# A change to a kernel

A Trainium2 kernel in raw Bass. Each change is traced through the code before it is run; then its result is given, and at the end why.

## The inputs

From the reference program:

~~~python
D_MODEL = 1024
BATCH = 1
SEQ = 512
DEPTH = 2
CHUNK = 64
N_B_LAYERS = DEPTH // 2
N_A_LAYERS = DEPTH - N_B_LAYERS
SSM_EXPAND = 2
SSM_D_INNER = SSM_EXPAND * D_MODEL
SSM_HEAD_DIM = 64
SSM_HEADS = SSM_D_INNER // SSM_HEAD_DIM
SSM_GROUPS = 8
SSM_HEADS_PER_GROUP = SSM_HEADS // SSM_GROUPS
SSM_STATE = 128
SSM_CONV = 4
SSM_CONV_DIM = SSM_D_INNER + 2 * SSM_GROUPS * SSM_STATE
SSM_IN_DIM = 2 * SSM_D_INNER + 2 * SSM_GROUPS * SSM_STATE + SSM_HEADS
SSD_CHUNK = CHUNK
DT_MIN = 0.001
DT_MAX = 0.1
DIFF_HEAD_DIM = 64
DIFF_V_DIM = 2 * DIFF_HEAD_DIM
DIFF_HEADS = D_MODEL // DIFF_V_DIM
DIFF_WIDTH = DIFF_HEADS * DIFF_V_DIM
KV_DIM = DIFF_HEADS * 2 * DIFF_HEAD_DIM + DIFF_WIDTH
Q_BLOCK = 128
ALIBI_MAX_EXP = 8.0
EPS = 1e-5
DEPTH_2 = 1
N_META = 16
D_MIX = D_MODEL
D_POOL = D_MIX // 4
POOL_WINDOWS = (2, 4, 8, 16)
POOL_GROUPS = len(POOL_WINDOWS)
POOL_GW = D_POOL // POOL_GROUPS
D_CONV = D_MIX // 4
CONV_K = 31
D_RNN = D_MIX - D_POOL - D_CONV
RG_HEADS = 8
def setup_inputs(seed=0):
    out = dict(first_inputs(seed))
    for name, value in second_inputs(seed + 1).items():
        if name != "x":
            out[name + "_2"] = value
    return out
def setup_inputs(seed=0):
    import zlib
    import numpy as np
    out = dict(_drawn_inputs(seed))
    spreads = {}
    factors = {'a_conv_b': 4.003,
     'kv_norm_g': 2.69,
     'b_norm_g': 2.713,
     'b_sub_g': 3.797,
     'convb_dw_b_2': 5.932,
     'convb_ln_g_2': 3.73,
     'convb_ln_b_2': 8.0,
     'rg_b_a_2': 62.382,
     'rg_b_x_2': 36.152}
    for name, (base, spread) in spreads.items():
        noise = np.random.default_rng([zlib.crc32(name.encode()), seed]).standard_normal(out[name].shape)
        drawn = base * np.exp(spread * noise) if base else spread * noise
        out[name] = __import__('jax').numpy.asarray(drawn.astype(out[name].dtype))
    for name, factor in factors.items():
        out[name] = (out[name] * factor).astype(out[name].dtype)
    return out
~~~

## The kernel

This version passes the check below. Parts that the changes do not touch are left out, as marked.

~~~python
import math
from contextlib import ExitStack
import concourse.bass as bass
from concourse import mybir
ALU = mybir.AluOpType
ACT = mybir.ActivationFunctionType
AX = mybir.AxisListType
F32 = mybir.dt.float32
F32R = mybir.dt.float32r
P = 128
D = 1024
KT = D // P
# ... lines 13 to 23 left out
LAMBDA_INIT = 0.8 - 0.6 * math.exp(-0.3)
DW_K = 31
POOL_PAD = 16
U_DT = 0
U_MAMBA = 1
U_WOUT = U_MAMBA + 6 * GROUPS
U_ATT = U_WOUT + 16
U_BOUT = U_ATT + 4 * HEADS
# ... lines 32 to 46 stand in the diff
M_BOUT = M_ATT + 4 * HEADS
M_IN2 = M_BOUT + 16
M_OUT2 = M_IN2 + 14
M_MLP = M_OUT2 + 8
M_DOWN = M_MLP + UP_PLAIN
C_GROUP = 0
GW = 24
C_ANORM = C_GROUP + GW * GROUPS
# ... lines 55 to 62 left out
C_DWW = C_PSC + 2
# ... lines 64 to 66 left out
C_RGW = C_LNB + 2
# ... lines 68 to 78 left out
class Lin:
    def __init__(self, c, k=0, reg=None):
        self.c, self.k, self.reg = c, k, reg
    def __add__(self, n):
        return Lin(self.c + n, self.k, self.reg)
    def __sub__(self, n):
        return self + (-n)
    def __mul__(self, n):
        return Lin(self.c * n, self.k * n, self.reg)
    @property
    def half(self):
        assert self.k % 2 == 0
        return Lin(self.c // 2, self.k // 2, self.reg)
    @property
    def par(self):
        assert self.k % 2 == 0
        return self.c % 2
    @property
    def v(self):
        return self.c if self.reg is None or self.k == 0 else self.reg * self.k + self.c
# ... lines 99 to 117 left out
def ds(at, n):
    return bass.ds(at, n) if not isinstance(at, int) else slice(at, at + n)
TOKENS2 = [(0, 128), (128, 128), (256, 128), (384, 128), (512, META)]
LOG1P_TERMS = 7
def build(nc, t):
    with ExitStack() as ctx:
# ... lines 124 to 128 left out
        a_hi = sb("a_hi", [P, KT, T2], F32R)
        a_lo = sb("a_lo", [P, KT, T2], F32R)
# ... lines 131 to 148 left out
        ARENA = 14248
        arena_at = -(-nc.sbuf_base // 32) * 32
        arena = sb("arena", [P, ARENA])
# ... lines 152 to 154 left out
        def place(*shape, at=None):
            at = top[0] if at is None else at
            n = math.prod(shape)
            top[0] = at + n
            assert top[0] <= ARENA, top[0]
            v = arena[:, at:at + n]
# ... lines 161 to 168 left out
        decay_in = place(HPG, NT, P, at=0)
# ... lines 170 to 185 left out
        gsq = place(2, SEQ, at=MIX)
        yoff = place(2, SEQ - P, at=MIX)
        x_tok = place(NT, D, at=0)
        dts = [place(SEQ, at=DTS + SEQ * i) for i in range(8)]
# ... lines 190 to 192 left out
        sq = place(2, T2, at=0)
# ... lines 194 to 196 left out
        asc = place(2 * P * 10, at=0)
        awt = place(10, P)
        aq = place(2, SEQ, at=KT * T2)
# ... lines 200 to 212 left out
        rr = place(T2, at=0)
# ... lines 214 to 225 left out
        def over(name, at, words, dt=F32R, base=None):
            return nc.alloc_sbuf_tensor_at(name, [P, words], dt, offset=(arena_at if base is None else base) + 4 * at)
        def blocks_of(v):
            return v.rearrange("p (k m) -> p k m", m=P)
        sum_pr = arena[:, 0:1024].rearrange("p (k a m) -> p k a m", k=4, a=2)
        sum_q = blocks_of(arena[:, 1024:1536])
        sum_u = blocks_of(mixw[:, 1024:1536])
        keep_m5 = arena[:, 1536:1792]
        keep_u2 = mixw[:, 1536:1792]
        fts = [arena[:, 1792 + 1024 * i:2816 + 1024 * i].rearrange("p (a b) -> p a b", a=2) for i in range(2)]
        pair_raw = (arena[:, 9984:12032].rearrange("p (k a m) -> p k a m", k=KT, a=2),
                    w_raw.rearrange("p u k m -> p (u k m)").rearrange("p (k a m) -> p k a m", k=KT, a=2))
# ... lines 238 to 244 stand in the diff
        t_lo = [a_lo[:, 0:4, 256:512]] + [of_four(over(f"t{i}_lo", 4864 + 2048 * (i - 2), 1024)[:, :]) for i in (2, 3, 4)]
        def slots(a, q, w):
            a = a[:, :].rearrange("p (h k m) -> p h k m", h=2, k=4)
            return {"A": a, "Q": blocks_of(q[:, :]),
                    "PR": w[:, 1, :, :].rearrange("p (k a) m -> p k a m", a=2),
                    "U": w[:, 0, 0:4, :], "D": w[:, 0, 4:8, :]}
        s_hi = slots(over("pair_hi", 12032, 1024), over("q_hi", 0, 512, base=mixw_at), w_hi)
        s_lo = slots(over("pair_lo", 13056, 1024), over("q_lo", 512, 512, base=mixw_at), w_lo)
        top[0] = 6 * T2 + 2 * SEQ
        osb = place(NT, D)
        gout = place(D)
        scratch = place(NT, SEQ)
        S = {}
# ... lines 258 to 276 left out
        for name, before in (("w_raw0", "x_in0"), ("w_raw1", "x_in1"), ("w_sum", "xw_ready"), ("w_hi", "mexp_ready"),
                             ("w_lo", "bt_ready"), ("w_pe", "tpx_ready"), ("w_kept", "dec_ready"), ("w_relu", "gsd_ready"),
                             ("w_added", "s_ready"), ("t_sum", "u_ready"), ("t_hi", "gsr_ready"), ("half_read", "st_ready"),
# ... lines 280 to 301 left out
        for half in range(2):
            for i in range(PAIRS[half]):
                q = PAIR0[half] + i
                raw_count[q] = 1 + sum(raw_count.get((j, i % 2), 0) for j in range(q))
                raw_count[q, i % 2] = 1
                if i:
                    for name, p in (("M1", q), ("M4", q - 1), ("M6", q), ("M2", q), ("M5", q), ("M7", q), ("M3", q)):
                        pe_count[name, p] = len(pe_count) + 1
                else:
                    for name in ("M1", "M5", "M6", "M2", "M7", "M3"):
                        pe_count[name, q] = len(pe_count) + 1
            pe_count["M4", q] = len(pe_count) + 1
        LO_ORDER = ("Q", "A", "PR", "U", "D")
        def on_pe(name, q):
            return S["w_pe"], USED + pe_count[name, q]
        def on_raw(q):
            return S[f"w_raw{(q - PAIR0[q >= PAIR0[1]]) % 2}"], 16 + 16 * raw_count[q]
        def on_sum(name, q):
            return S["w_sum"], USED + 3 * q + 1 + ("PR", "Q", "U").index(name)
        def on_hi(name, q):
            return S["w_hi"], USED + 5 * q + 1 + LO_ORDER.index(name)
        def on_lo(name, q):
            return S["w_lo"], USED + 5 * q + 1 + LO_ORDER.index(name)
        def on_kept(name, q):
            return S["w_kept"], USED + 3 * q + 1 + ("M1", "U2", "M5").index(name)
        def on_relu(name, q):
            return S["w_relu"], USED + 2 * q + 1 + ("C11", "C21").index(name)
        def on_added(name, q):
            return S["w_added"], USED + 2 * q + 1 + ("C22", "C12").index(name)
        def raw_of(q):
            return pair_raw[(q - PAIR0[q >= PAIR0[1]]) % 2].rearrange("p (h k) a m -> p h k a m", h=2)
# ... lines 333 to 342 left out
        def _(sp):
            def load(u, w, k0, col):
                if u.reg is not None or u.c >= 2:
                    sp.wait_ge(S["lo_ready"], (u - 1).v)
                src = w.rearrange("(k p) m -> p k m", p=P)[:, k0:k0 + KT, ds(col.v, P)]
                sp.dma_start(w_raw[:, u.par, :, :], src).then_inc(S[f"raw{u.par}"], 16)
# ... lines 349 to 351 left out
            sp.dma_start(ident, t["consts"][:, K_ID:K_ID + P]).then_inc(S["con_in"], 16)
            for i in range(4):
                if i == 1:
                    load(Lin(U_MAMBA), t["a_w_in"], 0, ssd_cols(Lin(0))[0])
                if i == 3:
                    sp.dma_start(wdt, t["w_dt"]).then_inc(S["raw0"], 16)
                sp.dma_start(x_tok[:, :, 256 * i:256 * i + 256], t["x"].rearrange("(t p) d -> p t d", p=P)
# ... lines 359 to 361 left out
            with sp.Fori(0, 3) as i:
# ... lines 363 to 367 left out
            with sp.Fori(0, 2) as i:
# ... lines 369 to 371 left out
            def head(n):
# ... lines 373 to 375 left out
                for j in (q, *v) if q < v[0] else (*v, q):
                    if j == q:
                        load(u + q, t["b_w_in"], 0, n * P)
                    elif odd_head(n):
                        load(u + j, t["b_w_in"], 0, (n + (j - 3)) * P + D)
                    else:
                        load_values(u + j, j - v[0], n * P + D)
            def load_values(u, part, col):
                sp.wait_ge(S["lo_ready"], (u - 1).v)
                src = t["w_kv"].rearrange("(k p) m -> p k m", p=P)[:, 4 * part:4 * part + 4, ds(col.v, 2 * P)]
                sp.dma_start(value_block(w_raw, u), src).then_inc(S[f"raw{u.par}"], 16)
            head(Lin(0))
            head(Lin(1))
            with sp.Fori(0, 3) as i:
                head(Lin(2, 2, i))
                head(Lin(3, 2, i))
            for half in range(2):
                for p in range(4):
                    u = Lin(U_BOUT + 4 * half + p)
                    sp.wait_ge(S["lo_ready"], u.c - 1)
                    sp.dma_start(w_raw[:, u.par, :, :].rearrange("p (k a) m -> p k (a m)", a=2),
                                 t["b_w_out"].rearrange("(k p) m -> p k m", p=P)
                                 [:, 4 * half:4 * half + 4, 2 * P * p:2 * P * p + 2 * P]).then_inc(S[f"raw{u.par}"], 16)
            for n, c in enumerate(IN2_TILES):
                if n >= 12:
                    sp.wait_ge(S["unit_done"], U_IN2 + n - 1)
                load(Lin(U_IN2 + n), t["w_in_2"], 0, Lin(c * P))
            sp.wait_ge(S["unit_done"], U_OUT2 - 1)
            load(Lin(U_OUT2), t["w_out_2"], 0, Lin(0))
            sp.wait_ge(S["unit_done"], U_OUT2)
            load(Lin(U_OUT2 + 1), t["w_out_2"], 0, Lin(P))
            sp.wait_ge(S["unit_done"], U_OUT2 + 1)
            load(Lin(U_OUT2 + 2), t["w_out_2"], 0, Lin(2 * P))
            load(Lin(U_OUT2 + 3), t["w_out_2"], 0, Lin(3 * P))
            with sp.Fori(0, 2) as i:
                for m in (Lin(4, 2, i), Lin(5, 2, i)):
                    load(m + U_OUT2, t["w_out_2"], 0, m * P)
            def load_pair(q):
                i = q - PAIR0[q >= PAIR0[1]]
                src = t["w_up_2"].rearrange("(k p) m -> p k m", p=P)
                c0 = P * (UP_PLAIN + 2 * q if q < PAIR0[1] else 16 + 2 * i)
                sp.dma_start(pair_raw[i % 2].rearrange("p k a m -> p k (a m)"), src[:, :, c0:c0 + 2 * P]
                             ).then_inc(on_raw(q)[0], 16)
            def load_pairs(qs):
                for q in qs:
                    sp.wait_ge(*on_lo("D", q - 2))
                    load_pair(q)
            for m in range(UP_PLAIN):
                load(Lin(U_MLP + m), t["w_up_2"], 0, Lin(m * P))
# ... lines 425 to 442 stand in the diff
                sp.dma_start(wide_block(w_raw, u), t["w_down_2"].rearrange("(k p) m -> p k m", p=P)
                             [:, 16 + 2 * (n % 8):18 + 2 * (n % 8), SEQ * (n // 8):SEQ * (n // 8) + SEQ]
                             ).then_inc(S[f"raw{u.par}"], 16)
            for i in range(NT):
                for f, ready, n in ((0, *(("left_done", i + 1) if i < NT - 1 else ("left_end", 1))), (1, "out_done", i + 1)):
                    sp.wait_ge(S[ready], n)
                    sp.dma_start(t["out"][P * i:P * i + P, SEQ * f:SEQ * f + SEQ],
                                 osb[:, i, SEQ * f:SEQ * f + SEQ]).then_inc(S[f"out{f}"], 16)
            for f in range(2):
                sp.wait_ge(S[f"out{f}"], 16 * NT)
# ... lines 453 to 500 left out
        def _(pe):
            mm, tp = nc.tensor.matmul, nc.tensor.transpose
            def tile_of(u, m, xh, xl, wide, k0=0, first=True, last=True, ks=range(KT), ready=None,
                        begin=None, end=None, lo="lo_ready", free=None, mark=None):
                begin = ks[0] == 0 if begin is None else begin
                end = ks[-1] == KT - 1 if end is None else end
                if free is not None:
                    pe.wait_ge(S["acc_read"], free)
                elif first and begin and (m.reg is not None or m.c >= 2):
                    pe.wait_ge(S["acc_read"], (m - 1).v)
                pe.wait_ge(S[lo], 1 if lo == "half_lo" else (u + 1).v)
                if wide:
                    outs = [(psum[:, 2 * m.par + a, 0:HALF2], HALF2 * a, HALF2) for a in range(2)]
                else:
                    outs = [(acc(m), 0, SEQ)]
                for i, k in enumerate(ks):
                    if ready is not None:
                        pe.wait_ge(S[ready[0]], ready[1] + i)
                    for n, (wv, xv) in enumerate(((w_hi, xh), (w_hi, xl), (w_lo, xh))):
                        for out, c0, cn in outs:
                            ins = mm(out, wv[:, u.par, k, :], xv[:, k0 + k, c0:c0 + cn],
                                     start=(first and begin and i == 0 and n == 0),
                                     stop=(last and end and i == len(ks) - 1 and n == 2), skip_group_check=True)
                if end:
                    ins.then_inc(S["unit_done"], 1)
                if mark is not None:
                    ins.then_inc(mark, 1)
# ... lines 528 to 568 left out
            tile_of(u, m, a_hi, a_lo, False, ks=range(2), ready=("x_lo", 1))
            turn_x(range(6, KT))
            tile_of(u, m, a_hi, a_lo, False, ks=range(2, KT), ready=("x_lo", 3))
            u, m = u + 1, m + 1
            tile_of(u, m, a_hi, a_lo, False, ks=range(3))
            pe.wait_ge(S["dtw_ready"], 1)
            dt_products()
            tile_of(u, m, a_hi, a_lo, False, ks=range(3, 5))
            pe.wait_ge(S["rs_ready"], 1)
            spread(bank(4), stat_at(X_RS), TOKENS1, S["rb_ready"])
            tile_of(u, m, a_hi, a_lo, False, ks=range(5, KT))
# ... lines 580 to 624 left out
            def group(g, turn=None):
                u, m, s = g * 6 + U_MAMBA, g * 6 + M_MAMBA, g - 1
                tile_of(u, m, a_hi, a_lo, False)
# ... lines 628 to 630 left out
                tile_of(u + 1, m + 1, a_hi, a_lo, False)
                ssd_states(s)
                tile_of(u + 2, m + 2, a_hi, a_lo, False)
                ssd_y(s)
                tile_of(u + 3, m + 3, a_hi, a_lo, False)
                tile_of(u + 4, m + 4, a_hi, a_lo, False)
                group_sums(s)
                tile_of(u + 5, m + 5, a_hi, a_lo, False, ks=range(6))
                group_spread(s)
                tile_of(u + 5, m + 5, a_hi, a_lo, False, ks=range(6, KT))
            def first_group(j, ks=range(KT)):
                tile_of(Lin(U_MAMBA + j), Lin(M_MAMBA + j), a_hi, a_lo, False, ks=ks)
            def turn_steps(v, at, ready=None):
                for c in range(NT):
                    ins = tp(bank(6)[:, at + 32 * c:at + 32 * c + 32], v[96:128, P * c:P * c + P],
# ... lines 646 to 672 left out
            def wout(j, m, k, ks=range(KT)):
                tile_of(m * 2 + (U_WOUT + j), m + (M_WOUT + j % 2), b_hi, b_lo, False, k * KT, k == 0, k == 1, ks)
# ... lines 675 to 733 left out
            def pair_values(u, m, part, tiles):
                pe.wait_ge(S["lo_ready"], (u + 1).v)
                for c in tiles:
# ... lines 737 to 739 left out
                    for k in range(4):
                        for n, (xv, wv) in enumerate(((a_hi, w_hi), (a_lo, w_hi), (a_hi, w_lo))):
# ... lines 742 to 753 left out
            def head(n, attend=True, finish=True):
                u, m, s, f = n * 4 + U_ATT, n * 4 + M_ATT, n - 1, n - 2
                first = n.reg is None and n.c == 0
                def proj(j, ks=range(KT)):
                    tile_of(u + j, m + j, *((a_hi, a_lo) if j == 0 else (b_hi, b_lo)), False, ks=ks,
# ... lines 759 to 874 left out
            def in2(n, ready=None, ks=range(KT), free=None):
                tile_of(Lin(U_IN2 + n), Lin(M_IN2 + n), a_hi, a_lo, True, ready=ready, ks=ks, free=free)
# ... lines 877 to 946 left out
            def out2(m, *part, lo="lo_ready"):
                tile_of(m + U_OUT2, m + M_OUT2, b_hi, b_lo, False, 0, True, True, *(part or (range(KT),)), lo=lo)
# ... lines 949 to 976 left out
            def x_block(v, k, j):
                return v[:, 4 * k:4 * k + 4, 256 * j:256 * j + 256]
            def m1(q):
                if q >= 2:
                    pe.wait_ge(*on_relu("C21", q - 2))
                pe.wait_ge(*on_lo("A", q))
                product("M1", q, s_hi["A"][:, 0], s_lo["A"][:, 0], x_block(a_hi, 0, 0), x_block(a_lo, 0, 0),
                        pair_a(q), True)
# ... lines 985 to 990 stand in the diff
                if q == PAIR0[q >= PAIR0[1]]:
                    pe.wait_ge(S["acc_read"], M_DOWN if q == 0 else M_DOWN + 8)
# ... lines 993 to 999 stand in the diff
                    q = PAIR0[half] + i
                    m1(q)
                    if i:
                        m4(q - 1)
                    else:
                        m5(q)
                    pe.wait_ge(*on_kept("M1", q))
                    product("M6", q, s_hi["Q"], s_lo["Q"], t_hi[1], t_lo[1], pair_a(q), False)
                    product("M2", q, s_hi["A"][:, 1], s_lo["A"][:, 1], x_block(a_hi, 1, 0), x_block(a_lo, 1, 0),
# ... lines 1009 to 1012 left out
                    product("M7", q, s_hi["PR"][:, :, 0], s_lo["PR"][:, :, 0], t_hi[2], t_lo[2], pair_a(q), False)
                    pe.wait_ge(*on_lo("U", q))
                    pe.wait_ge(*on_kept("M5", q))
                    product("M3", q, s_hi["U"], s_lo["U"], x_block(a_hi, 1, 1), x_block(a_lo, 1, 1),
                            bank(0)[:, 0:256], False)
                m4(q)
            tile_of(Lin(U_MLP), Lin(M_MLP), a_hi, a_lo, False, ready=("al_ready", KT + 1))
            pe.wait_ge(S["ss_ready"], 3 * (KT - 1))
            sums(bank(7), ssq, TOKENS1, S["nst_ready"])
            tile_of(Lin(U_MLP + 1), Lin(M_MLP + 1), a_hi, a_lo, False)
# ... lines 1023 to 1044 stand in the diff
            pairs(1)
            def residual_end():
                for j in range(4):
                    mm(bank(NT - 1)[:, P * j:P * j + P], res_scaled[:, j, :], ident,
                       is_transpose=True, start=(j == 0), stop=False, skip_group_check=True)
            def down(n, i):
                f, u, k0 = n // 8, Lin(U_LAST + n), 2 * (n % 8)
                wh, wl = wide_block(w_hi, u), wide_block(w_lo, u)
                for k in range(2):
# ... lines 1054 to 1058 left out
            for n in range(14):
                if n == 8:
                    pe.wait_ge(S["res_ready"], USED + 1)
# ... lines 1062 to 1078 left out
        def _(act):
            own = Steps(act, S["act_own"])
            ac = nc.scalar.activation
            def hi(u):
                act.wait_ge(S[f"raw{u.par}"], (u.half * 16 + 16).v)
                if u.reg is not None or u.c >= 2:
                    act.wait_ge(S["unit_done"], (u - 1).v)
                ac(w_hi[:, u.par, :, :], w_raw[:, u.par, :, :], ACT.Copy).then_inc(S["hi_ready"], 1)
            def whole(u):
                act.wait_ge(S[f"raw{u.par}"], (u.half * 16 + 16).v)
                for k in range(KT):
                    ins = ac(w_raw[:, u.par, k, :], w_raw[:, u.par, k, :], ACT.Copy, scale=gfm[:, k:k + 1])
# ... lines 1091 to 1093 left out
            def turned_high(ks):
                for k in ks:
                    act.wait_ge(S["x_tp"], k + 1)
                    ac(a_hi[:, k, 0:SEQ], bank(2 + k % 6), ACT.Copy,
                       scale=par[:, C_ANORM + k:C_ANORM + k + 1]).then_inc(S["x_hi"], 1)
            def turned_copies(ks):
                for k in ks:
                    act.wait_ge(S["x_lo"], k + 1)
                    ac(h[:, k, META:T2], bank(2 + k % 6), ACT.Copy).then_inc(S["x_cpa"], 1)
# ... lines 1103 to 1122 left out
            root(stat_at(X_SD), stat_at(X_SUM), eps1, 1.0 / D, S["xsd_ready"])
# ... lines 1124 to 1126 left out
            ac(rt[:, 0:SEQ], bank(4), ACT.Copy).then_inc(S["rt_ready"], 1)
# ... lines 1128 to 1141 left out
            def decays(s):
# ... lines 1143 to 1156 left out
                ac(b_tok.rearrange("p c n -> p (c n)"), bank(2)[:, 0:(NT - 1) * P],
                   ACT.Copy).then_inc(S["bt_ready"], 1)
# ... lines 1159 to 1174 left out
            def output_high(s):
                act.wait_ge(S["un_ready"], (s + 1).v)
                for j in range(2):
                    ac(row(b_hi, s * 2 + j, 0, SEQ), gun[:, j, :], ACT.Copy,
# ... lines 1179 to 1227 left out
            def token_sums():
                act.wait_ge(S["dt_tp"], 1)
                ac(tok[:, 0, :, :].rearrange("p b c -> p (b c)"), bank(6)[:, 0:P], ACT.Copy).then_inc(S["tok_ready"], 1)
# ... lines 1231 to 1236 left out
            def wout_tile(m, j, prep=True):
# ... lines 1238 to 1242 left out
                ac(row(a_hi, m, 0, SEQ), row(h, m, META, T2), ACT.Copy,
# ... lines 1244 to 1263 left out
            def b_operand(ks):
                for k in ks:
                    ac(b_hi[:, k, 0:SEQ], h[:, k, META:T2], ACT.Copy,
# ... lines 1267 to 1271 left out
            root(stat_at(N_SD), bank(7)[:, 0:NT], eps1, 1.0 / D, S["nsd_ready"])
            act.wait_ge(S["nrb_ready"], 1)
            ac(rt[:, 0:SEQ], bank(6), ACT.Copy).then_inc(S["nrt_ready"], 1)
# ... lines 1275 to 1281 left out
            def exps(s, q):
                n = P * (q + 1)
                act.wait_ge(S["mx_ready"], (s * NT + (q + 1)).v)
                own.mark(ac(stat_at(A_NB + 2 * q, 2), stat_at(A_MX + 2 * q, 2), ACT.Copy, scale=-0.125))
# ... lines 1286 to 1289 left out
            def copy_weights(b, q0, q1, s, n):
                first, last = q0 * (q0 + 1) // 2, q1 * (q1 + 1) // 2
                act.wait_ge(S["wt_tp"], (s * 3 + n).v)
                ac(awt[:, first:last, :].rearrange("p a b -> p (a b)"), bank(b)[:, 0:P * (last - first)],
                   ACT.Copy).then_inc(S["wt_ready"], 1)
            def out_high(f):
                act.wait_ge(S["og_ready"], (f + 1).v)
                ac(row(b_hi, f + KT, 0, SEQ), aog, ACT.Copy, scale=spl[:, 5, 0:1]).then_inc(S["oh_ready"], 1)
# ... lines 1298 to 1348 left out
            def bout_tile(m, u=None):
                act.wait_ge(S["acc_read"], (m + (M_BOUT + 9)).v)
                ac(row(a_hi, m, META, T2), row(h, m, META, T2), ACT.Copy,
# ... lines 1352 to 1367 left out
            ac(stat[0:META, N_SD + 4:N_SD + 5], bank(5)[0:META, 0:1], ACT.Sqrt, scale=1.0 / D,
               bias=eps2[0:META, :]).then_inc(S["nsd_ready"], 1)
            root(stat_at(N_SD), bank(7)[:, 0:NT], eps1, 1.0 / D, S["nsd_ready"])
            act.wait_ge(S["r1_ready"], 1)
            root(stat_at(N_SD), stat_at(N_R2), eps2, 1.0 / D, S["nsd_ready"])
            ac(bnst[:, 0, 0:1], one, ACT.Sigmoid)
            act.wait_ge(S["nrb_ready"], 3)
            ac(rr[:, META:T2], bank(4), ACT.Copy).then_inc(S["rr_ready"], 1)
            ac(rr[:, 0:META], bank(7)[:, 0:META], ACT.Copy).then_inc(S["rr_ready"], 1)
            ac(rt[:, META:T2], bank(5), ACT.Copy).then_inc(S["rr_ready"], 1)
# ... lines 1378 to 1403 left out
            def rnn_high(p):
                for j in (2 * p, 2 * p + 1):
                    act.wait_ge(S["yc_ready"], j + 1)
                    ac(b_hi[:, 4 + j, 0:SEQ], xc[:, j, META:T2], ACT.Copy).then_inc(S["yh_ready"], 1)
            def first_tap_long(j):
                act.wait_ge(S["acc_read"], M_IN2 + 2 * j + 2)
                at = C_DWW + DW_K * j + DW_K - 1
                ac(dwo[:, j, :], cu[:, j, DW_K - 1 + META:DW_K - 1 + T2], ACT.Identity, scale=par[:, at:at + 1],
                   bias=par[:, C_DWB + j:C_DWB + j + 1]).then_inc(S["tap0_ready"], 1)
            def first_tap_short(j):
                act.wait_ge(S["acc_read"], M_IN2 + 5 + j)
                at = C_RGW + 4 * j + 3
                ac(xc[:, j, :], cxp[:, 3:3 + T2], ACT.Identity, scale=par[:, at:at + 1],
# ... lines 1417 to 1447 left out
            ac(stat[:, DEC:DEC + 1], one, ACT.Copy).then_inc(S["hi_ready"], 1)
# ... lines 1449 to 1455 left out
            for j in range(2):
                ac(yf[2 + j], bank(6 + j), ACT.Copy).then_inc(S["yf_ready"], 1)
            act.wait_ge(S["poolm_ready"], 1)
            for j in range(2):
                ac(yf[j], bank(4 + j), ACT.Copy, scale=par[:, C_PSC + j:C_PSC + j + 1]).then_inc(S["yf_ready"], 1)
# ... lines 1461 to 1463 left out
            for k in (2, 3, 0, 1):
                ac(b_hi[:, k, 0:SEQ], yf[k], ACT.Copy).then_inc(S["yh_ready"], 1)
            rnn_high(0)
            rnn_high(1)
            def out2_tile(m):
                if m.reg is None and m.c == 0:
# ... lines 1470 to 1472 left out
                    for i, ready in ((0, "half_hi"), (1, "hi_ready")):
                        ac(w_hi[:, u.par, 4 * i:4 * i + 4, :], w_raw[:, u.par, 4 * i:4 * i + 4, :], ACT.Copy
# ... lines 1475 to 1479 left out
                ac(row(a_hi, m, 0, SEQ), row(h, m, META, T2), ACT.Copy,
# ... lines 1481 to 1486 left out
            def up(m, between=None):
                act.wait_ge(S["unit_done"], U_MLP + m + 1)
                if m >= 2:
                    act.wait_ge(S["fl_ready"], m - 1)
                v = fts[0][:, m % 2, :]
                ac(v, acc(Lin(M_MLP + m)), ACT.Relu).then_inc(S["acc_read"], 1)
                if between:
                    between()
                act.wait_ge(S["acc_read"], M_MLP + m + 1)
                ac(b_hi[:, m, 0:SEQ], v, ACT.Square)
                ac(v, v, ACT.Square).then_inc(S["fh_ready"], 1)
            def slot_free(name, q):
                half = int(q >= PAIR0[1])
                if q > PAIR0[half]:
                    act.wait_ge(*on_pe({"Q": "M6", "A": "M2", "PR": "M7", "U": "M3", "D": "M4"}[name], q - 1))
                elif name in ("Q", "A"):
                    if half:
                        act.wait_ge(*on_pe("M2", q - 1))
                else:
                    u = (U_DOWN, U_LAST)[half]
                    act.wait_ge(S["unit_done"], u - 1 if name == "PR" else u)
            def pair_hi(name, q):
                slot_free(name, q)
                if name in ("A", "D"):
                    act.wait_ge(*on_raw(q))
                    src = raw_of(q)[:, :, :, 0, :] if name == "A" else raw_of(q)[:, 1, :, 1, :]
                else:
                    act.wait_ge(*on_sum(name, q))
                    src = {"PR": sum_pr, "Q": sum_q, "U": sum_u}[name]
                ac(s_hi[name], src, ACT.Copy).then_inc(on_hi(name, q)[0], 1)
            def keep(name, q):
                if name == "M1":
                    act.wait_ge(*on_pe("M1", q))
                    if q == PAIR0[1]:
                        act.wait_ge(S["acc_read"], M_DOWN + 7)
                    elif q:
                        act.wait_ge(*on_relu("C11", q - 1))
                    out, v = bank(1)[:, 0:256], bank(2 + q % 2)[:, 0:256]
                elif name == "U2":
                    act.wait_ge(*on_pe("M6", q))
                    if q:
                        act.wait_ge(*on_added("C12", q - 1))
                    out, v = keep_u2, bank(2 + q % 2)[:, 0:256]
                else:
                    act.wait_ge(*on_pe("M5", q))
                    if q:
                        act.wait_ge(*on_added("C22", q - 1))
                    out, v = keep_m5, bank(0)[:, 0:256]
                ac(out, v, ACT.Copy).then_inc(on_kept(name, q)[0], 1)
            def first_row(q):
# ... lines 1537 to 1543 stand in the diff
                ac(fts[q % 2][:, 1, 0:256], bank(2 + q % 2)[:, 0:256], ACT.Relu, scale=-1.0
                   ).then_inc(on_relu("C21", q)[0], 1)
            def right_columns(q):
                act.wait_ge(*on_added("C12", q))
                v = fts[q % 2][:, :, 256:512]
                own.mark(ac(v, v, ACT.Relu))
            def row_of(q):
                return UP_PLAIN + 2 * q if q < PAIR0[1] else 2 * (q - PAIR0[1])
            def squares_high(q):
                act.wait_ge(*on_relu("C21", q))
# ... lines 1554 to 1558 left out
            def pairs(half):
                n, q0 = PAIRS[half], PAIR0[half]
                for i in range(n):
                    q = q0 + i
                    if half == 1 and i == 0:
                        keep("M1", q)
                    pair_hi("U", q)
                    if i:
                        keep("M1", q)
                        second_row(q - 1)
                    pair_hi("D", q)
                    if i:
                        right_columns(q - 1)
                    keep("U2", q)
                    if i == 0:
                        keep("M5", q)
                    if i < n - 1:
                        pair_hi("Q", q + 1)
                    if i:
                        squares_high(q - 1)
                    if i < n - 1:
                        pair_hi("A", q + 1)
                    if i:
                        keep("M5", q)
# ... lines 1583 to 1588 left out
                    if i < n - 1:
                        pair_hi("PR", q + 1)
# ... lines 1591 to 1598 left out
            ac(gfm[:, :], par[:, C_MLP:C_MLP + KT], ACT.Copy, scale=-1.0).then_inc(S["t_hi"], 1)
            act.wait_ge(S["t_sum"], USED + 1)
            for k in range(4):
                ins = ac(t_f32[0][:, k, :], t_f32[0][:, k, :], ACT.Copy, scale=par[:, C_MLP + k:C_MLP + k + 1])
            ins.then_inc(S["t_hi"], 1)
            def turned_hi(i):
                act.wait_ge(S["t_sum"], USED + T_SUM[i])
                ac(t_hi[i - 1], t_f32[i - 1], ACT.Copy).then_inc(S["t_hi"], 1)
            hi(Lin(U_MLP + 2))
            act.wait_ge(S["nst_ready"], 5)
# ... lines 1609 to 1638 stand in the diff
                hi(Lin(U_LAST + 3, 2, i))
            for n in (10, 11):
                hi(Lin(U_LAST + n))
                for i in (2 * n - 20, 2 * n - 19):
                    act.wait_ge(S["left_add"], i + 1)
                    ac(scratch[:, i, :], osb[:, i, 0:SEQ], ACT.Square, accum_out=stat_at(O_LEFT + i, 1)
                       ).then_inc(S["left_sq"], 1)
            for n in range(12, 16):
                hi(Lin(U_LAST + n))
            act.wait_ge(S["left_ready"], 1)
            for i in range(NT):
                if i < NT - 1:
                    act.wait_ge(S["right_add"], i + 1)
                    v = osb[:, i, SEQ:D]
# ... lines 1653 to 1656 left out
                root(stat_at(O_SD + i, 1), stat_at(O_SUM + i, 1), stat_at(O_BIAS + i, 1), 1.0 / D, S["osum_ready"])
            act.wait_ge(S["ors_ready"], NT)
            act.wait_ge(S["left_ready"], 2)
            ac(osb[:, NT - 1, 0:SEQ], osb[:, NT - 1, 0:SEQ], ACT.Copy, scale=stat_at(O_RS + NT - 1, 1)
               ).then_inc(S["left_end"], 1)
        @block.vector
        def _(dve):
# ... lines 1664 to 1668 left out
            def lo(u):
                dve.wait_ge(S["hi_ready"], (u + 1).v)
                tt(w_lo[:, u.par, :, :], w_raw[:, u.par, :, :], f32(w_hi[:, u.par, :, :]), ALU.subtract
                   ).then_inc(S["lo_ready"], 1)
# ... lines 1673 to 1697 left out
            def turned_low(ks):
                for k in ks:
                    dve.wait_ge(S["x_hi"], k + 1)
                    stt(a_lo[:, k, 0:SEQ], bank(2 + k % 6), par[:, C_ANORM + k:C_ANORM + k + 1],
                        f32(a_hi[:, k, 0:SEQ]), ALU.mult, ALU.subtract).then_inc(S["x_lo"], 1)
# ... lines 1703 to 1919 left out
            def wout_tile(m, u, out):
# ... lines 1921 to 1925 left out
                stt(row(a_lo, m, 0, SEQ), row(h, m, META, T2), par[:, ds((m + C_KVN).v, 1)],
                    f32(row(a_hi, m, 0, SEQ)), ALU.mult, ALU.subtract).then_inc(S["al_ready"], 1)
# ... lines 1928 to 1963 left out
            def biased(s, q):
                n, at = P * (q + 1), P * q * (q + 1)
                dve.wait_ge(S["sc_ready"], (s * NT + (q + 1)).v)
                for i in range(2):
                    ins = stt(asc[:, at + n * i:at + n * i + n], dist[:, SEQ - n:SEQ], stat_at(SLOPE, 1),
# ... lines 1969 to 1971 left out
                nc.vector.tensor_reduce(stat_at(A_MX + 2 * q, 2), asc[:, at:at + 2 * n].rearrange(
                    "p (a b) -> p a b", a=2), AX.X, ALU.max).then_inc(S["mx_ready"], 1)
            def weigh(s, q):
                n, at = P * (q + 1), P * q * (q + 1)
                dve.wait_ge(S["ex_ready"], (s * 8 + (2 * q + 2)).v)
                own.mark(nc.vector.reciprocal(stat_at(A_RC + 2 * q, 2), stat_at(A_SUM + 2 * q, 2)))
                own.mark(ts(asc[:, at + n:at + 2 * n], asc[:, at + n:at + 2 * n], stat_at(A_RC + 2 * q + 1, 1),
                            stat_at(LAM, 1), ALU.mult, ALU.mult))
                stt(asc[:, at:at + n], asc[:, at:at + n], stat_at(A_RC + 2 * q, 1), asc[:, at + n:at + 2 * n],
# ... lines 1981 to 2067 left out
            own.mark(cp(a_hi[:, :, 0:META], mg[:, :, :]))
            own(tt(a_lo[:, :, 0:META], mg[:, :, :], f32(a_hi[:, :, 0:META]), ALU.subtract))
# ... lines 2070 to 2098 left out
            def mixer_low(m):
                dve.wait_ge(S["yh_ready"], m + 1)
                stt(a_lo[:, m, META:T2], h[:, m, META:T2], gfm[:, m:m + 1], f32(a_hi[:, m, META:T2]),
# ... lines 2102 to 2133 left out
            def long_tap():
                j, k = taps.pop(0)
                src = cu[:, j, DW_K - 1 - k + META:DW_K - 1 - k + T2]
                at = C_DWW + DW_K * j + DW_K - 1 - k
# ... lines 2138 to 2141 left out
                ins = stt(dwo[:, j, :], src, par[:, at:at + 1], dwo[:, j, :], ALU.mult, ALU.add)
# ... lines 2143 to 2147 left out
            def short_conv(j):
                c = xc[:, j, :]
                for k in (2, 1, 0):
# ... lines 2151 to 2156 left out
                    at = C_RGW + 4 * j + k
                    ins = stt(c, cxp[:, k:k + T2], par[:, at:at + 1], c, ALU.mult, ALU.add)
# ... lines 2159 to 2290 left out
            def out2_tile(m):
# ... lines 2292 to 2306 left out
                stt(row(a_lo, m, 0, SEQ), row(h, m, META, T2), par[:, ds((m + C_MLP).v, 1)],
                    f32(row(a_hi, m, 0, SEQ)), ALU.mult, ALU.subtract).then_inc(S["al_ready"], 1)
# ... lines 2309 to 2315 left out
            def pair_sums(q, names):
                v = raw_of(q)
                for name in names:
                    if q:
                        dve.wait_ge(*on_lo(name, q - 1))
                    if name == "PR":
                        dve.wait_ge(*on_raw(q))
                        tt(sum_pr, v[:, 0], v[:, :, :, 1, :].rearrange("p h k m -> p k h m"), ALU.add
                           ).then_inc(S["w_sum"], 1)
                    elif name == "Q":
                        dve.wait_ge(*on_sum("PR", q))
                        tt(sum_q, sum_pr[:, :, 1, :], v[:, 0, :, 0, :], ALU.add).then_inc(S["w_sum"], 1)
                    else:
                        dve.wait_ge(*on_sum("Q", q))
                        tt(sum_u, sum_q, v[:, 1, :, 0, :], ALU.add).then_inc(S["w_sum"], 1)
            def pair_lo(name, q):
                dve.wait_ge(*on_hi(name, q))
                v = raw_of(q)
                src = {"PR": sum_pr, "Q": sum_q, "U": sum_u, "D": v[:, 1, :, 1, :], "A": v[:, :, :, 0, :]}[name]
                tt(s_lo[name], src, f32(s_hi[name]), ALU.subtract).then_inc(S["w_lo"], 1)
            def row_of(q):
                return UP_PLAIN + 2 * q if q < PAIR0[1] else 2 * (q - PAIR0[1])
            def b_pair(q):
                dve.wait_ge(S["fh_ready"], UP_PLAIN + 2 * q + 2)
# ... lines 2340 to 2350 left out
            def pairs(half):
                n, q0 = PAIRS[half], PAIR0[half]
                for i in range(n):
                    q = q0 + i
                    pair_lo("U", q)
                    if i < n - 1:
                        pair_sums(q + 1, ("PR",))
                    pair_lo("D", q)
                    if i < n - 1:
                        pair_sums(q + 1, ("Q", "U"))
                        pair_lo("Q", q + 1)
                        pair_lo("A", q + 1)
# ... lines 2363 to 2367 left out
                    else:
                        pair_lo("PR", q + 1)
                    add_c12(q)
                u = (U_DOWN, U_LAST)[half]
                lo(Lin(u))
                lo(Lin(u + 1))
                b_pair(q)
            def t_step(ins):
                ins.then_inc(S["t_sum"], 1)
            def scaled_minus(i, k0, j):
                for k in range(4):
                    ins = stt(t_f32[i - 1][:, k, :], h[:, k0 + k, META + 256 * j:META + 256 * j + 256],
# ... lines 2380 to 2386 stand in the diff
                tt(b_lo[:, m, 0:SEQ], fts[0][:, m % 2, :], f32(b_hi[:, m, 0:SEQ]), ALU.subtract
                   ).then_inc(S["fl_ready"], 1)
            dve.wait_ge(S["acc_read"], M_MLP)
            t_step(tt(t_f32[0], h[:, 0:4, META:META + 256], h[:, 0:4, META + 256:T2], ALU.subtract))
            dve.wait_ge(S["t_hi"], USED + 2)
            scaled_minus(2, 4, 1)
            lo(Lin(U_MLP + 2))
            dve.wait_ge(S["nsd_ready"], 5)
            nc.vector.reciprocal(stat_at(N_RS), stat_at(N_SD)).then_inc(S["nrs_ready"], 1)
            dve.wait_ge(S["t_sum"], USED + 2)
            scaled_minus(3, 0, 0)
# ... lines 2398 to 2420 stand in the diff
            own.mark(tt(stat_at(O_INV, 1), stat_at(N_SD + NT - 1, 1), stat_at(N_SD + NT - 1, 1), ALU.mult))
            own.mark(nc.vector.reciprocal(inv_row, rt[:, SEQ - P:SEQ]))
            for m in range(8):
                u = U_DOWN + 2 * m
# ... lines 2425 to 2434 stand in the diff
                dve.wait_ge(S["acc_read"], M_DOWN + m + 1)
                own.mark(tt(h[:, m, META:T2], h[:, m, META:T2], part, ALU.add))
                if m < 7:
                    lo(Lin(u + 3))
            pairs(1)
            blocks = [(m, i, q) for m in range(KT) for i in range(4) for q in range(4)]
            def turn_residual(count):
                for _ in range(count):
# ... lines 2443 to 2447 left out
            for n in range(2, 16):
# ... lines 2449 to 2459 left out
                if n == 12:
                    dve.wait_ge(S["left_sq"], NT)
                    own.mark(ts(stat_at(O_BIAS), stat_at(O_LEFT), 1.0 / D, EPS2, ALU.mult, ALU.add))
# ... lines 2463 to 2470 left out
            def add_right(i):
                dve.wait_ge(S["right_done"], i + 1)
                stt(osb[:, i, SEQ:D], bank(i), stat_at(N_R2 + i, 1), osb[:, i, SEQ:D], ALU.mult, ALU.add
# ... lines 2474 to 2476 left out
            for i in range(NT):
# ... lines 2478 to 2480 left out
                v = osb[:, i, SEQ:D] if i < NT - 1 else bank(i)
                stt(osb[:, i, SEQ:D], v, stat_at(O_RS + i, 1), gout[:, SEQ:D], ALU.mult, ALU.mult
# ... lines 2483 to 2488 left out
def ssd_cols(g):
    return [g * P + 2 * DINNER, g * P + (2 * DINNER + D), g * 256 + DINNER, g * 256 + (DINNER + P),
# ... lines 2491 to 2527 left out
def kernel(**inputs):
# ... lines 2529 to 2543 left out
    for at, name in ((C_ANORM, "a_norm_g"), (C_KVN, "kv_norm_g"), (C_BN, "b_norm_g"), (C_FIN, "final_norm_g"),
# ... lines 2545 to 2548 left out
        par[:, at:at + v.shape[1]] = v
# ... lines 2550 to 2555 left out
    for at, name, n in ((0, "pool_w_2", 4), (2, "rg_w_a_2", 8), (6, "rg_w_x_2", 8)):
        for k in range(n):
            o = 64 * (k % 2)
            bd[o:o + 64, at + k // 2, o:o + 64] = x[name][0][k]
# ... lines 2560 to 2571 left out
    t["out"] = nc.dram_tensor("out", (SEQ, D), F32, kind="ExternalOutput").ap()
    build(nc, t)
    r = run_bass_kernel_spmd(nc, [arrays], core_ids=[0])
    return r.results[0]["out"].reshape(1, SEQ, D)
~~~

## The check

Each version is built for the chip and then run in the instruction-level simulator with its race detector on. The run must end, and the outputs must be finite and agree with the reference within bounds. A version can fail by a data race, a semaphore race, a deadlock, NaN or inf, wrong values, a read of memory that it has not written, or a refusal by the build. The simulator fills memory that was never written with NaN and refuses most reads of bytes that still belong to an earlier tile.

## Change 1, to the kernel above

~~~diff
--- before.py
+++ after.py
@@ -32,15 +32,16 @@
 U_IN2 = U_BOUT + 8
 U_OUT2 = U_IN2 + 14
 U_MLP = U_OUT2 + 8
-UP_PLAIN = 6
+UP_PLAIN = 4
 U_DOWN = U_MLP + UP_PLAIN
 U_LAST = U_DOWN + 16
 U_END = U_LAST + 16
-PAIRS = (5, 8)
-PAIR0 = (0, 5)
+PAIRS = (6, 8)
+PAIR0 = (0, 6)
 USED = GROUPS
-T_SUM = {2: 2, 3: 3, 4: 5}
-T_DONE = 7
+T_SUM = {2: 2, 3: 3, 4: 6}
+T_LOW = {2: 4, 3: 5, 1: 7, 4: 8}
+T_HIGH = {2: 3, 3: 4, 4: 5, 1: 6}
 M_MAMBA = 1
 M_WOUT = M_MAMBA + 6 * GROUPS
 M_ATT = M_WOUT + 8
@@ -238,7 +239,7 @@
         inv_row = arena[:, 14080:14080 + P]
         res_scaled = arena[:, 0:4 * P].rearrange("p (k m) -> p k m", k=4)
         t_f32 = [fts[1].rearrange("p a (c b) -> p (a c) b", c=2)] + [
-            arena[:, at:at + 1024].rearrange("p (k b) -> p k b", k=4) for at in (0, 8960, 13056)]
+            arena[:, at:at + 1024].rearrange("p (k b) -> p k b", k=4) for at in (0, 8960, 8960)]
         def of_four(v):
             return v.rearrange("p (k b) -> p k b", k=4)
         t_hi = [a_hi[:, 0:4, 256:512]] + [of_four(over(f"t{i}_hi", 3840 + 2048 * (i - 2), 1024)[:, :]) for i in (2, 3, 4)]
@@ -425,18 +426,18 @@
             load_pair(0)
             sp.wait_ge(S["lo_ready"], U_DOWN)
             load_pair(1)
-            load_pairs(range(2, 5))
-            sp.wait_ge(*on_lo("D", 3))
+            load_pairs(range(2, PAIR0[1]))
+            sp.wait_ge(*on_lo("D", 5))
             for m in range(8):
                 for k in range(2):
                     load(Lin(U_DOWN + 2 * m + k), t["w_down_2"], k * KT, Lin(m * P))
                 if m == 2:
                     sp.wait_ge(*on_lo("D", 4))
-                    load_pair(5)
+                    load_pair(PAIR0[1])
             sp.wait_ge(S["lo_ready"], U_LAST)
-            load_pair(6)
-            load_pairs(range(7, 13))
-            sp.wait_ge(*on_lo("D", 12))
+            load_pair(PAIR0[1] + 1)
+            load_pairs(range(PAIR0[1] + 2, PAIR0[1] + PAIRS[1]))
+            sp.wait_ge(*on_lo("D", 13))
             for n in range(16):
                 u = Lin(U_LAST + n)
                 sp.wait_ge(S["lo_ready"], u.c - 1)
@@ -985,6 +986,8 @@
             def m4(q):
                 pe.wait_ge(*on_added("C22", q))
                 pe.wait_ge(*on_lo("D", q))
+                if q == 0:
+                    pe.wait_ge(S["t_sum"], USED + T_LOW[4])
                 product("M4", q, s_hi["D"], s_lo["D"], t_hi[3], t_lo[3], pair_a(q), False)
             def m5(q):
                 pe.wait_ge(*on_lo("PR", q))
@@ -993,7 +996,7 @@
                 else:
                     pe.wait_ge(*on_added("C12", q - 1))
                 if q == 0:
-                    pe.wait_ge(S["t_sum"], USED + T_DONE + 1)
+                    pe.wait_ge(S["t_sum"], USED + T_LOW[1])
                 product("M5", q, s_hi["PR"][:, :, 1], s_lo["PR"][:, :, 1], t_hi[0], t_lo[0], bank(0)[:, 0:256], True)
             def pairs(half):
                 for i in range(PAIRS[half]):
@@ -1023,22 +1026,17 @@
             tile_of(Lin(U_MLP + 2), Lin(M_MLP + 2), a_hi, a_lo, False, ks=range(4))
             pe.wait_ge(S["nrs_ready"], 3)
             spread(bank(4), stat_at(N_RS), TOKENS1, S["nrb_ready"])
+            tile_of(Lin(U_MLP + 3), Lin(M_MLP + 3), a_hi, a_lo, False, ks=range(4), mark=S["half_read"])
             tile_of(Lin(U_MLP + 2), Lin(M_MLP + 2), a_hi, a_lo, False, ks=range(4, KT))
-            for m in range(3, UP_PLAIN - 2):
-                tile_of(Lin(U_MLP + m), Lin(M_MLP + m), a_hi, a_lo, False)
-            m = UP_PLAIN - 2
-            tile_of(Lin(U_MLP + m), Lin(M_MLP + m), a_hi, a_lo, False, ks=range(4))
-            tile_of(Lin(U_MLP + m + 1), Lin(M_MLP + m + 1), a_hi, a_lo, False, ks=range(4), mark=S["half_read"])
-            tile_of(Lin(U_MLP + m), Lin(M_MLP + m), a_hi, a_lo, False, ks=range(4, KT))
-            tile_of(Lin(U_MLP + m + 1), Lin(M_MLP + m + 1), a_hi, a_lo, False, ks=range(4, KT))
+            tile_of(Lin(U_MLP + 3), Lin(M_MLP + 3), a_hi, a_lo, False, ks=range(4, KT))
             pairs(0)
-            pe.wait_ge(*on_relu("C11", 4))
+            pe.wait_ge(*on_relu("C11", PAIR0[1] - 1))
             pe.wait_ge(S["fl_ready"], KT)
             with pe.Fori(0, 4) as i:
                 for m in (Lin(0, 2, i), Lin(1, 2, i)):
                     for k in range(2):
                         if k == 0 and m.c == 1:
-                            pe.wait_ge(*on_added("C12", 4))
+                            pe.wait_ge(*on_added("C12", PAIR0[1] - 1))
                         if k == 1 and m.c == 0:
                             pe.wait_ge(S["fl_ready"], 16)
                         tile_of(m * 2 + (U_DOWN + k), m + M_DOWN, b_hi, b_lo, False, k * KT, k == 0, k == 1)
@@ -1537,7 +1535,7 @@
                 act.wait_ge(*on_pe("M2", q))
                 act.wait_ge(S["fl_ready"], UP_PLAIN + 2 * max(q - 1, 0))
                 if q == 1:
-                    act.wait_ge(S["t_sum"], USED + T_DONE + 1)
+                    act.wait_ge(S["t_sum"], USED + T_LOW[1])
                 ac(fts[q % 2][:, 0, 0:256], bank(1)[:, 0:256], ACT.Relu).then_inc(on_relu("C11", q)[0], 1)
             def second_row(q):
                 act.wait_ge(*on_pe("M4", q))
@@ -1609,30 +1607,25 @@
             root(stat_at(N_SD), bank(7)[:, 0:NT], eps2, 1.0 / D, S["nsd_ready"])
             up(0)
             turned_hi(2)
+            turned_hi(3)
             hi(Lin(U_MLP + 3))
             up(1)
-            turned_hi(3)
-            hi(Lin(U_MLP + 4))
             act.wait_ge(S["nrb_ready"], 4)
             ac(rt[:, 0:SEQ], bank(4), ACT.Square).then_inc(S["nrt_ready"], 1)
-            up(2)
             turned_hi(4)
-            hi(Lin(U_MLP + 5))
-            up(3)
+            act.wait_ge(S["half_read"], USED + 1)
+            ac(t_hi[0], t_f32[0], ACT.Copy).then_inc(S["t_hi"], 1)
             pair_hi("Q", 0)
             pair_hi("A", 0)
-            act.wait_ge(S["half_read"], USED + 1)
-            ac(t_hi[0], t_f32[0], ACT.Copy).then_inc(S["t_hi"], 1)
             pair_hi("PR", 0)
-            up(4)
-            up(5, lambda: keep("M1", 0))
+            up(2)
+            up(3, lambda: keep("M1", 0))
             pairs(0)
             with act.Fori(0, 7) as i:
                 hi(Lin(U_DOWN + 2, 2, i))
                 hi(Lin(U_DOWN + 3, 2, i))
-            pair_hi("Q", 5)
-            pair_hi("A", 5)
-            pair_hi("PR", 5)
+            for name in ("Q", "A", "PR"):
+                pair_hi(name, PAIR0[1])
             pairs(1)
             with act.Fori(0, 4) as i:
                 hi(Lin(U_LAST + 2, 2, i))
@@ -2380,7 +2373,7 @@
                               gfm[:, k0 + k:k0 + k + 1], t_f32[0 if i == 2 else 1][:, k, :], ALU.mult, ALU.subtract)
                 t_step(ins)
             def t_low(i):
-                dve.wait_ge(S["t_hi"], USED + {2: 3, 3: 4, 4: 5, 1: 6}[i])
+                dve.wait_ge(S["t_hi"], USED + T_HIGH[i])
                 t_step(tt(t_lo[i - 1], t_f32[i - 1], f32(t_hi[i - 1]), ALU.subtract))
             def plain_low(m):
                 dve.wait_ge(S["fh_ready"], m + 1)
@@ -2398,23 +2391,19 @@
             t_low(2)
             plain_low(0)
             lo(Lin(U_MLP + 3))
+            t_low(3)
+            dve.wait_ge(S["t_sum"], USED + T_LOW[3])
             scaled_minus(4, 4, 0)
-            t_low(3)
             plain_low(1)
-            lo(Lin(U_MLP + 4))
-            dve.wait_ge(S["t_sum"], USED + T_DONE - 1)
-            t_low(4)
-            plain_low(2)
-            lo(Lin(U_MLP + 5))
+            dve.wait_ge(S["t_sum"], USED + T_SUM[4])
             pair_sums(0, ("PR", "Q", "U"))
-            plain_low(3)
             pair_lo("Q", 0)
-            dve.wait_ge(S["t_sum"], USED + T_DONE)
             pair_lo("A", 0)
             t_low(1)
             pair_lo("PR", 0)
-            plain_low(4)
-            plain_low(5)
+            t_low(4)
+            plain_low(2)
+            plain_low(3)
             pairs(0)
             dve.wait_ge(S["nrt_ready"], 2)
             own.mark(tt(stat_at(N_R2), stat_at(N_RS), stat_at(N_RS), ALU.mult))
@@ -2425,10 +2414,9 @@
                 if m < 7:
                     lo(Lin(u + 2))
                 else:
-                    pair_sums(5, ("PR", "Q", "U"))
-                    pair_lo("Q", 5)
-                    pair_lo("A", 5)
-                    pair_lo("PR", 5)
+                    pair_sums(PAIR0[1], ("PR", "Q", "U"))
+                    for name in ("Q", "A", "PR"):
+                        pair_lo(name, PAIR0[1])
                 dve.wait_ge(S["unit_done"], u + 2)
                 part = fts[0][:, 0, :]
                 tt(part, acc(Lin(M_DOWN + m)), rt[:, 0:SEQ], ALU.mult).then_inc(S["acc_read"], 1)
~~~

### Trace

1. Hunks, in order.
- Constants: `UP_PLAIN` 6→4, `PAIRS` (6, 8), `PAIR0` (0, 6); the t step numbers become `T_SUM`, `T_LOW`, `T_HIGH`.
- `t_f32[3]` moves from arena word 13056 to 8960.
- SP: the pair indices and the `on_lo("D", ·)` waits are renumbered.
- PE `m4`: new wait on `T_LOW[4]` at q == 0; `m5` now waits `T_LOW[1]`.
- PE plain tiles: the fourth tile's first half is placed before the second half of the third, with `mark=half_read`; the down waits are renumbered.
- ACT `first_row`: new constant. ACT and DVE schedules: two `up` tiles fewer, the t steps reordered.
- DVE `t_low` wait table; the down tail uses `PAIR0[1]`.

2. Counts of `t_sum` (above USED) in DVE order: the A sum 1, `scaled_minus(2)` 2, `scaled_minus(3)` 3, `t_low(2)` 4, `t_low(3)` 5, `scaled_minus(4)` 6, `t_low(1)` 7, `t_low(4)` 8. The tables say 2, 3, 6 and 4, 5, 7, 8. Counts of `t_hi` on ACT: `gfm` 1, scaled `t_f32[0]` 2, then turned 2, 3, 4 give 3, 4, 5, and `t_hi[0]` gives 6. `T_HIGH` agrees.

3. Does moving `t_f32[3]` onto 8960..9984 destroy something? `t_f32[2]` is there. Its readers are `turned_hi(3)` (t_hi 4) and `t_low(3)`, which waits for that. `scaled_minus(4)` follows `dve.wait_ge(S["t_sum"], USED + T_LOW[3])`, so both reads are over. The `over` tensor t4_lo is also at 4864 + 4096 = 8960. Hence `t_low(4)` subtracts in place, with the same [P, 4, 256] layout and equal addresses. A tensor_tensor in fp32 streams each element before its own write, and the Trainium skill's VectorE page gives that op no two-port mode. `turned_hi(4)` has read it by t_hi 5, which `t_low(4)` waits for. No overlap remains unordered.

4. `t_f32[1]` at 0..1024 is overwritten by `sum_pr`. Its readers are `turned_hi(2)`, `t_low(2)`, `scaled_minus(3)` and `scaled_minus(4)`. The wait `T_SUM[4]` = 6 before `pair_sums(0, ...)` covers them all. The removed `T_DONE` wait before `pair_lo("A", 0)` guarded 13056, which no t buffer uses any longer.

5. Does PE read t operands early? M5(0) waits 7, so t_hi/t_lo of blocks 1, 2 and 3 (7, 4, 5) are complete for M5, M6 and M7. M4(0) reads block 4 and waits 8. Later pairs follow on the same queue.

6. `t_hi[0]` is `a_hi[:, 0:4, 256:512]`. The last plain reads of k 0..3 are in tile U_MLP+3's first half, which carries the mark; tile U_MLP+2's first half precedes it. The skill's TensorE page says matmuls complete in program order. Later halves touch k 4..7 only. `t_lo[0]` is written after t_hi 6, thus also after half_read.

7. Can the new interleaving deadlock? Tile 2 needs acc_read M_MLP+1 (`up(0)`) and lo(U_MLP+2). The spread needs `nrs_ready`, from an early DVE op. Tile 3 needs acc_read M_MLP+2 (`up(1)`) and lo(U_MLP+3). ACT before `up(1)` needs t_sum 2 and 3, and unit_done U_MLP+2, from tile 1. DVE's lo(U_MLP+3) follows `plain_low(0)`, fed by `up(0)`. ACT then waits nrb_ready 4 (spread issued before tile 3), t_sum 6 (behind t_hi 4) and half_read. All are already upstream.

8. Then `pair_hi("Q", 0)` needs the sums, which need raw 0; SP loads it after lo_ready U_MLP+2. PR needs unit_done U_DOWN−1. `up(2)` needs fl_ready 1 and `up(3)` fl_ready 2, both issued earlier on DVE. `keep("M1", 0)` inside `up(3)` needs M1, which needs `pair_lo("A", 0)`; nothing there needs plain_low(2) or (3). M5 needs acc_read M_DOWN, given before the `between` call. The chain ends.

9. Slots: U_MLP = 127, so U_DOWN = 131 and U_LAST = 147, both odd as 133 and 149 were. PR lies in slot 1, last held by unit 129; the wait of 130 covers it. U and D lie in slot 0, last held by unit 130; the wait of 131 covers it.

10. SP: pair 5 uses `w_raw` (i = 5, odd), so waiting D of 5 rather than 3 before U_DOWN loads is required and present. Pair 6 takes `pair_raw[0]`, last used by pair 4; the wait on D 4 precedes it. Pair 7 takes `w_raw` after lo_ready U_LAST. Pair 13 is the last user of `w_raw`, waited by D 13. Columns: 4 + 12 = 16, then 16..31.

11. `load_pair(0)` now starts two units earlier: the last load waits lo_ready 129, meaning lo(128). Is 9984..12032 still in use? hi(128) waited unit_done 127, so every out2 product is complete and the mixer operands are consumed. The statistics scratch of the last out2 tile is in omitted lines; the visible `sq` is at word 0. No printed reader of 9984..12032 is left.

12. Half 1 now begins at even q = 6, so `first_row(6)` writes `fts[0]`, where DVE's `part` for m = 7 lives. Could it overwrite `part` before the h add? M5(6) waits acc_read M_DOWN+8, which orders only the write. ACT issues `pair_hi("Q", 7)` earlier in the loop; it waits `on_sum("Q", 7)`, a DVE op after the h add on a strict FIFO, the add itself carrying `own.mark`. `first_row`'s call is in omitted lines, apparently after that, since no printed line before the gap calls it. This closes on the printed order.

13. Other parity effects: M1(6) goes to bank 2 and waits C21(4), the last reader. `keep("M1", 6)` waits acc_read M_DOWN+7. M_DOWN is 131, still odd, so the accumulator parity is as before. `first_row(1)` over `t_f32[0]` waits `T_LOW[1]`, after both readers. Down waits C11(5) and C12(5). fl_ready sums to 4 + 12 = 16.

14. Forecast: counts, slots and waits agree throughout. The riskiest new access is the in-place `t_low(4)` at 8960, closed by `T_LOW[3]` before `scaled_minus(4)` and the new `m4` wait. Remaining doubt rests on the earlier `load_pair(0)` and on the fts parity, whose neighbours are partly omitted. The version is expected to pass.

Verdict before the run: it passes the check (chance of passing: 80 in 100).

### Result

The version passed the check. It also gave the right result on a Trainium2 chip.

## Why change 1 passed

A near version failed with a data race:

~~~text
RaceCondition: Single-core race (core 0)
WRITE(arena) without proper synchronization with prior op READ(arena) which is DVE instruction #1044, but this WRITE is only synchronized with DVE instructions through #1042.
Prior Instruction I-9490 : DVE TensorScalarPtr out=[dt.float32@arena_set+9216:[[14248, 128], [1, 256]]] in=[dt.float32@h_set+2656:[[4224, 128], [1, 256]], dt.float32@gfm_set+5:[[8, 128], [1, 1]], dt.float32@arena_set+256:[[14248, 128], [1, 256]]] op0=AluOpType.mult reverse0=False op1=AluOpType.subtract reverse1=False apply_transpose=False is_tensor_scalar_addr=False is_scalar_tensor_tensor=True is_tensor_tensor_scan=False negate_second_output=False 
[cut]
~~~

From that version to this one:

~~~diff
--- before.py
+++ after.py
@@ -2396,4 +2396,5 @@
             scaled_minus(4, 4, 0)
             plain_low(1)
+            dve.wait_ge(S["t_sum"], USED + T_SUM[4])
             pair_sums(0, ("PR", "Q", "U"))
             pair_lo("Q", 0)
~~~

The break that the near version shows is in the first 1024 words of the arena. `t_f32[1]` lies at 0..1024, and `sum_pr` is `arena[:, 0:1024]`. The last reader of `t_f32[1]` is `scaled_minus(4, 4, 0)`, t_sum step 6. Soon afterwards `pair_sums(0, ("PR", "Q", "U"))` overwrites those words on the same engine.

The old schedule put `dve.wait_ge(S["t_sum"], USED + T_DONE - 1)`, value 6, before `pair_sums`; `scaled_minus(4)` was then step 5, so it was covered. The change removes that wait. `T_LOW[3]`, value 5, stands before the read and cannot cover it. `dve.wait_ge(S["t_sum"], USED + T_SUM[4])`, value 6, does.

The near version lacks only that line. Its message names the reader exactly: output arena+9216 = 8960+256, h+2656 = 5·528+16, gfm+5 and input arena+256. That is `scaled_minus(4)` at k = 1. The write's own line is cut; the first printed write to arena words 256..511 after that read is the `sum_pr` add, and the added wait stands right before it. The message says the write is ordered only through #1042, while the reader is #1044.

The rule follows from the message and the repair: program order on DVE does not count as ordering for a write after a read. The Trainium skill measures only same-engine read-after-write as stale. No chip run of the near version is shown.

The trace in hindsight. The forecast was right. Step 4 decided it: it lists all four readers of `t_f32[1]` and closes them with `T_SUM[4]` = 6, the line the near version lacks. Recounted: `scaled_minus(2)` 2, `scaled_minus(3)` 3, `t_low(2)` 4, `t_low(3)` 5, `scaled_minus(4)` 6, `t_low(1)` 7, `t_low(4)` 8; U_MLP 127, U_DOWN 131, U_LAST 147. These counts hold. Step 13 speaks of "both readers" of `t_f32[0]` and leaves out `scaled_minus(2)`, which reads it too; that is t_sum step 2, so `T_LOW[1]` = 7 covers it and the conclusion stands. The last step ranked the in-place `t_low(4)` as riskiest; that access is also sound, but the near failure lies in words 0..1024. Steps 11 and 12 rested partly on left-out lines; the simulator run reported no race for the earlier `load_pair(0)` or the `fts` parity, and the chip run gave the right result.

To carry over. When a change reorders steps that reuse one scratch range and drops a semaphore wait, list every reader that wait covered, those on the writer's own engine too, and recount that the replacement value includes the last reader.
